# A change to a kernel

A Trainium2 kernel in Tile. Each change is traced through the code before it is run; then its result is given, and at the end why.

## The inputs

From the reference program:

~~~python
D_MODEL = 1024
BATCH = 1
SEQ = 512
DEPTH = 2
GRID_W = 64
CTX_LEN = 256
HEAD_DIM = 64
MIX_HALF = D_MODEL // 2
N_MOD = 9
D_FF = ((8 * D_MODEL // 3 + 127) // 128) * 128
EPS = 1e-6
ROPE_THETA = 10000.0
NEG = -1e30
N_EVEN = (DEPTH + 1) // 2
N_ODD = DEPTH // 2
A_HEADS = MIX_HALF // HEAD_DIM
A_KV_HEADS = A_HEADS // 4
WINDOW = 128
A_BLOCK = 128
A_W = A_HEADS * HEAD_DIM
A_KV = A_KV_HEADS * HEAD_DIM
B_GROUPS = MIX_HALF // HEAD_DIM
B_CHUNK = 128
B_W = B_GROUPS * HEAD_DIM
EVEN_SPLIT = [A_W, A_W + A_KV, A_W + 2 * A_KV, A_W + 2 * A_KV + B_W]
EVEN_IN = A_W + 2 * A_KV + 2 * B_W
EVEN_MIX = A_W + B_W
POOL_WINDOWS = (2, 4, 8, 16)
C_GROUPS = len(POOL_WINDOWS)
C_W = MIX_HALF
C_GROUP_W = C_W // C_GROUPS
D_HEADS = MIX_HALF // HEAD_DIM
D_W = D_HEADS * HEAD_DIM
NA_ROWS = 8
NA_COLS = 16
ODD_SPLIT = [C_W, C_W + D_W, C_W + 2 * D_W]
ODD_IN = C_W + 3 * D_W
ODD_MIX = C_W + D_W
kernel_name = 'hybrid_dit_prefix_trunk'
_drawn_inputs = setup_inputs
def setup_inputs(seed: int = 0) -> dict:
    key = jax.random.key(seed)
    ks = jax.random.split(key, 24)
    f32 = jnp.float32
    def nrm(k, shape, sd):
        return jax.random.normal(k, shape, f32) * sd
    d = D_MODEL
    return {
        'x': nrm(ks[0], (BATCH, SEQ, d), 1.0),
        'c': nrm(ks[1], (BATCH, d), 1.0),
        'ctx': nrm(ks[2], (BATCH, CTX_LEN, d), 1.0),
        'c_ctx': nrm(ks[3], (d,), 1.0),
        'ada_w': nrm(ks[4], (DEPTH, d, N_MOD * d), 0.5 * d ** -0.5),
        'ada_b': nrm(ks[5], (DEPTH, N_MOD * d), 0.02),
        'norm_g': 1.0 + nrm(ks[6], (DEPTH, 3, d), 0.05),
        'ffn_w_gu': nrm(ks[7], (DEPTH, 2, d, 2 * D_FF), d ** -0.5),
        'ffn_w_down': nrm(ks[8], (DEPTH, 2, D_FF, d), D_FF ** -0.5),
        'ev_w_in': nrm(ks[9], (N_EVEN, d, EVEN_IN), d ** -0.5),
        'ev_w_out': nrm(ks[10], (N_EVEN, EVEN_MIX, d), EVEN_MIX ** -0.5),
        'a_q_gain': 1.0 + nrm(ks[11], (N_EVEN, HEAD_DIM), 0.05),
        'a_k_gain': 1.0 + nrm(ks[12], (N_EVEN, HEAD_DIM), 0.05),
        'a_sink': nrm(ks[13], (N_EVEN, A_HEADS), 0.5),
        'b_v_gain': 1.0 + nrm(ks[14], (N_EVEN, B_W), 0.05),
        'b_ws': nrm(ks[15], (N_EVEN, B_GROUPS, B_CHUNK, B_CHUNK), B_CHUNK ** -0.5),
        'b_bias': 1.0 + nrm(ks[16], (N_EVEN, B_GROUPS, B_CHUNK), 0.1),
        'od_w_in': nrm(ks[17], (N_ODD, d, ODD_IN), d ** -0.5),
        'od_w_out': nrm(ks[18], (N_ODD, ODD_MIX, d), ODD_MIX ** -0.5),
        'c_w_pool': nrm(ks[19], (N_ODD, C_GROUPS, C_GROUP_W, C_GROUP_W), C_GROUP_W ** -0.5),
        'c_scale': 1.0 + nrm(ks[20], (N_ODD, C_W), 0.1),
        'd_q_gain': 1.0 + nrm(ks[21], (N_ODD, HEAD_DIM), 0.05),
        'd_k_gain': 1.0 + nrm(ks[22], (N_ODD, HEAD_DIM), 0.05),
        'd_rpb': nrm(ks[23], (N_ODD, D_HEADS, 2 * NA_ROWS - 1, 2 * NA_COLS - 1), 0.5),
    }
def setup_inputs(seed=0):
    import zlib
    import numpy as np
    out = dict(_drawn_inputs(seed))
    spreads = {}
    factors = {'ctx': 3.138,
     'a_q_gain': 8.0,
     'a_k_gain': 8.0,
     'a_sink': 8.0,
     'b_v_gain': 8.0,
     'b_bias': 3.708,
     'c_scale': 3.056,
     'd_q_gain': 8.0,
     'd_k_gain': 8.0,
     'd_rpb': 8.0}
    for name, (base, spread) in spreads.items():
        noise = np.random.default_rng([zlib.crc32(name.encode()), seed]).standard_normal(out[name].shape)
        drawn = base * np.exp(spread * noise) if base else spread * noise
        out[name] = jnp.asarray(drawn.astype(out[name].dtype))
    for name, factor in factors.items():
        out[name] = (out[name] * factor).astype(out[name].dtype)
    return out
~~~

## The kernel

This version passes the check below. Parts that the changes do not touch are left out, as marked.

~~~python
from contextlib import ExitStack
import numpy as np
import concourse.bass as bass
import concourse.tile as tile
# ... lines 5 to 10 stand in the diff
D = 1024
KC = 8
TX = 512
TC = 256
T = TX + TC
FF = 2816
NFF = FF // 128
EPS = 1e-6
NEG = -1e30
XG = (0, TX, 0)
CG = (TX, TC, 1)
X0 = (0, 256, 0)
X1 = (256, 256, 0)
KSTART = (0, 8, 24, 32)
POOL_W = (2, 4, 8, 16)
ADA_GAP = 2500.0
LEADS = [400.0, 600.0]
C_ID, C_MASK, C_COS, C_SIN, C_COL, C_INV, C_END = 0, 128, 384, 896, 1408, 1504, 1568
def shape_constants():
    c = np.zeros((128, C_END), np.float32)
    p = np.arange(128)
    c[:, C_ID:C_ID + 128] = np.eye(128, dtype=np.float32)
    kk = np.arange(128)
    c[:, C_MASK:C_MASK + 128] = np.where(kk[None, :] >= p[:, None], 0.0, NEG)
    c[:, C_MASK + 128:C_MASK + 256] = np.where(kk[None, :] <= p[:, None], 0.0, NEG)
# ... lines 36 to 42 left out
    for i, m in enumerate((0, 1, 3)):
        qc = 16 * m + cq
        qs = np.clip(qc - 8, 0, 48)
        kc = KSTART[m] + np.arange(32)
        ok = (kc[None, :] >= qs[:, None]) & (kc[None, :] < qs[:, None] + 16)
        c[:, C_COL + 32 * i:C_COL + 32 * i + 32] = np.where(ok, 0.0, NEG)
    for g, w in enumerate(POOL_W):
# ... lines 50 to 54 left out
class Machine:
# ... lines 56 to 65 left out
    def free(ap):
        n = 1
        for _, k in ap.ap[1:]:
            n *= k
        return n
    def rows(self, ap):
        name = ap.tensor.name
        if name not in self.mem:
            rows, key = [], getattr(ap.tensor, "cap_key", None)
            if key is not None:
                past = self.past.setdefault(key, [])
                bufs = ap.tensor.tag_meta.bufs or 1
                if len(past) >= bufs:
                    rows.append([0, 1 << 30, 0, 128, 0.0, "", self.last(past[-bufs])])
                past.append(name)
            self.mem[name] = rows
        if ap.space != bass.MemoryType.SB:
            return self.mem[name], (0, 1 << 30, 0, 128)
        step, parts = ap.ap[0]
        p0, lo = divmod(ap.offset, step) if step else (0, ap.offset)
        hi = lo + 1
        for st, n in ap.ap[1:]:
            if st > 0:
                hi += st * (n - 1)
            else:
                lo += st * (n - 1)
        return self.mem[name], (lo, hi, p0, p0 + parts)
# ... lines 93 to 98 left out
    def after(self, reads, writes, eng=None):
        t = 0.0
        for ap, w in [(a, False) for a in reads] + [(a, True) for a in writes]:
            rows, (lo, hi, p0, p1) = self.rows(ap)
# ... lines 103 to 168 left out
class Sched:
# ... lines 170 to 178 left out
    def now(self):
        return self.m.t["pe"]
    def at(self, reads=(), writes=(), slack=0.0, eng=None, lead=0.0):
        return lambda: max(self.m.after(reads, writes) - slack, self.m.t[eng] - lead if eng else 0.0)
# ... lines 183 to 192 left out
    def add(self, lane, gen, cond=0.0):
        if not self.lanes[lane]:
            self.ready[lane] = cond
        self.lanes[lane].append(gen)
        return gen
# ... lines 198 to 216 left out
        for _ in range(40):
# ... lines 218 to 238 left out
        for _ in range(20000):
# ... lines 240 to 245 left out
    def done(self, gen):
        return not any(gen in q for q in self.lanes.values())
EV_PLAN = ["k,v,q0", "bv0", "q1", "bu0", "q2", "bv1", "bu1", "q3", "bv2", "o:g0,g1", "bu2", "bv3", "bu3", "o:a1,a2",
           "x:g3,a0", "x:g2,a3", "c:g3,a0", "c:g2,a3"]
OD_PLAN = ["k0,v0,q0", "q1", "v1", "k1", "k2", "v2", "q2", "k3", "p0", "q3", "p1", "p2", "v3", "o:p0,p1", "p3", "o:a0,a1",
           "0:a2,p2", "0:a3,p3", "1:a2,p2", "1:a3,p3"]
def trunk(ctx, tc, t, out, stop=None, dbg=None):
    nc = Machine(tc.nc)
    sch = Sched(nc)
    const = ctx.enter_context(tc.tile_pool(name="const", bufs=1))
    main = ctx.enter_context(tc.tile_pool(name="main", bufs=1))
    rawp = ctx.enter_context(tc.tile_pool(name="rawp", bufs=3))
    small = ctx.enter_context(tc.tile_pool(name="small", bufs=4))
    psp = ctx.enter_context(tc.tile_pool(name="psp", bufs=1, space=bass.MemoryType.PSUM))
    dramp = ctx.enter_context(tc.tile_pool(name="dramp", bufs=1, space=bass.MemoryType.DRAM))
    ident = const.tile([128, 128], F32, name="ident")
# ... lines 262 to 266 left out
    st = const.tile([128, KC, 32], F32, name="st")
# ... lines 268 to 270 left out
    bank_c = psp.tile([128, 512], F32, name="bank_c")
    bank_d = psp.tile([128, 512], F32, name="bank_d")
# ... lines 273 to 275 left out
    def copy(out, in_):
        if max(nc.t["act"], sch.now) + 300.0 < max(nc.t["dve"], sch.now):
            nc.scalar.copy(out, in_)
        else:
            nc.vector.tensor_copy(out, in_)
# ... lines 281 to 288 left out
        sch.later(sch.at([hi], slack=100.0, eng="dve", lead=300.0), lambda: nc.vector.tensor_sub(lo, src, hi.bitcast(F32)))
# ... lines 290 to 350 left out
    def cols_unit(w, c0):
        src = w[:, c0:c0 + 128].rearrange("(k p) f -> p k f", p=128)
        return [(lambda r: r.rearrange("p (k f) -> p k f", k=KC), src)]
    def cols2_unit(w, c0, c1):
        u = []
        for i, c in enumerate((c0, c1)):
            src = w[:, c:c + 64].rearrange("(k p) f -> p k f", p=128)
# ... lines 358 to 364 left out
    def ffn_plan(both, first=False):
# ... lines 366 to 377 left out
    def ffn_units(li, fi, both=True):
        gu, dn = t["ffn_w_gu"][li, fi], t["ffn_w_down"][li, fi]
        for kind, i in ffn_plan(both, (li, fi) == (0, 0)):
# ... lines 381 to 422 left out
    def chain(ps, w, grp):
        t0, n, _ = grp
        for k in range(KC):
            sch.wait_for(lambda: all(zdone[x] > k for x in zkeys(grp)))
# ... lines 427 to 434 left out
    def out_block(slots, units, li, vec, groups, banks, final=None, release=True, quiet=False, ready=None):
        nb, step = len(slots), len(banks) - 1
# ... lines 437 to 533 left out
    class Norm:
# ... lines 535 to 575 left out
        def wait(self, grp):
            sch.wait_for(lambda: sch.done(self.jobs[grp[0]]))
# ... lines 578 to 641 left out
    def ffn(pool, gb, li, fi, groups, final, early=None, gated=None):
        gate = 2 if fi == 0 else 8
        slots, everything = [], []
        def room(kind, grp):
            t0, n, _ = grp
# ... lines 647 to 649 left out
        def gu(c, wg, wu, grp, rooms=None):
# ... lines 651 to 654 left out
            t0, n, _ = grp
# ... lines 656 to 666 left out
        both, kept, cd = len(groups) == 2, {}, (bank_c, bank_d)
# ... lines 668 to 670 left out
        for kind, i in plan:
# ... lines 672 to 691 left out
            else:
                if gated is not None:
                    sch.wait_for(lambda: sch.done(gated))
# ... lines 695 to 716 left out
    def ffn_alloc(pool):
        def alloc(kind, grp, k=0):
            t0, n, _ = grp
# ... lines 720 to 727 left out
    def ffn_psum(name):
        pp = pool.enter_context(tc.tile_pool(name=name, bufs=1, space=bass.MemoryType.PSUM))
        return [pp.tile([128, 512], F32, name=f"gb{i}") for i in range(4)]
    def ffn_rooms():
        return {0: (bank_e, bank_f[:, 0:16]), 512: (gb[3], bank_f[:, 16:32])}
    with tc.manual_schedule():
        cst = t["consts"]
# ... lines 735 to 747 left out
        def load_x(i):
            src = t["x"][0, 128 * i:128 * i + 128, :] if i < 4 else t["ctx"][0, 128 * i - TX:128 * i - TX + 128, :]
# ... lines 750 to 763 left out
        for i, nm in enumerate(("a_q_gain", "a_k_gain", "d_q_gain", "d_k_gain")):
# ... lines 765 to 815 left out
        def first_mods():
            for k in range(KC):
# ... lines 818 to 831 left out
                two = bank_f[:, 256:384].rearrange("p (s b q) -> p s b q", s=2, b=2)[:, :, :, 0:2]
# ... lines 833 to 836 left out
                nc.vector.tensor_tensor(out=mods[0][:, 0:2, k], in0=two[:, :, 1], in1=half, op=ALU.add)
                m = mods[0][:, 1, k]
                nc.vector.scalar_tensor_tensor(out=m, in0=m, scalar=1.0, in1=vt[:, V_NG + k:V_NG + k + 1].to_broadcast([128, 2]),
                                               op0=ALU.add, op1=ALU.mult)
                there[0] = k + 1
            ada.fill()
        def more_loads():
            for i in range(7, 2 * KC):
                if i < 13:
                    while entered[0] <= i - 7:
                        yield 50.0
                    yield sch.at([], [xt[:, i - 7]])
                else:
                    while used[0] <= i - 9:
# ... lines 851 to 854 left out
        def first_alloc(kind, grp, k=0):
# ... lines 856 to 860 left out
        def enter_group(grp, tiles, rb):
            for i in tiles:
                yield from enter(i)
                entered[0] = i + 1
            a, b = tiles[0], tiles[-1] + 1
            yield sch.at([ss[:, a:b]], slack=100.0)
# ... lines 867 to 870 left out
            yield from modulate(0, 0, grp, r0[:, a:b], rb, first_alloc, there)
# ... lines 872 to 876 left out
        rooms = {(0, 0): (gb[0], gb[1]), (0, TX): (gb[2][:, 0:TC], gb[3][:, 0:TC]),
                 (1, 0): (bank_c, bank_d), (1, TX): (bank_e[:, 0:TC], bank_f[:, 0:TC])}
        def side_by_side(gu):
            sums = [[0, c, i, grp, rooms[c, grp[0]][i]] for c in range(2) for grp in (XG, CG) for i in range(2)]
            ws, ends = [], {}
            while sums:
# ... lines 883 to 885 left out
                best, when = None, sch.now + 500.0
                for x in sums:
                    k, c, i, (t0, n, _), ps = x
                    if zdone[t0] > k and len(ws) > 2 * c + i and (ps.tensor.name != bank_f.tensor.name or there[0] == KC):
                        at = max(sch.now, nc.after([zl[:, k, t0:t0 + n], ws[2 * c + i][1]], [ps] if k == 0 else [], "pe"))
                        if best is None or (at, c, k) < (when, best[1], best[0]):
                            best, when = x, at
                if best is None or when > sch.now:
                    nc.t["pe"] = max(sch.now + 20.0, min([when] + [sch.when(x) for x in sch.lanes if sch.lanes[x]] + [f() for f, _ in sch.late]))
                    continue
                k, c, i, (t0, n, _), ps = best
# ... lines 897 to 902 left out
                if best[0] == KC:
                    sums.remove(best)
                    for key in ((c, t0), (c, i, "w")):
                        ends[key] = ends.get(key, 0) + 1
                    if ends[c, i, "w"] == 2:
                        stream.release(ws[2 * c + i])
                    if ends[c, t0] == 2:
                        sch.flush()
                        gu(c, None, None, best[3], rooms[c, t0])
            return 2
        n1 = Norm(0, 3, ffn_alloc(fp), ffn_rooms())
        ffn(fp, gb, 0, 0, [XG, CG], n1, side_by_side, gated)
        if stop == "ffn00":
            n1.wait(XG)
            n1.wait(CG)
            dump_h()
            pool.close()
            return
        kvq = [stream.take() for _ in range(3)]
        for room, w in zip((bank_c, bank_d, bank_e), kvq):
            chain(room, w, XG)
        n1.wait(CG)
        pool.close()
# ... lines 926 to 940 stand in the diff
            nc.sync.dma_start(out=gbias[64 * hf:64 * hf + 64], in_=bsrc)
        slots = [mp.tile([128, 2, T], F32R, name=f"ms{i}") for i in range(4)]
# ... lines 943 to 949 stand in the diff
                return mp.tile([128, TX + 16], F32, tag=tag, name=tag)[:, 0:n]
            return mp.tile([128, n], F32, tag=tag, name=tag, bufs=bufs)
        used, BUFS = {}, {"rwx": 3, "rwc": 3, "gvx": 1, "gvc": 1, "gux": 1, "guc": 1}
        def claim(tag, n):
            sch.wait_for(lambda: used.get(tag, 0) < BUFS[tag])
            used[tag] = used.get(tag, 0) + 1
            return tmp(tag, n, BUFS[tag])
        def give(tag):
            used[tag] -= 1
        def kind_of(grp):
            return "x" if grp[1] == TX else "c"
        def proj(w, groups, after, release=True, rooms=(bank_c, bank_d)):
            for grp in groups:
                ps = soonest(rooms, grp[1])
# ... lines 964 to 967 left out
        M = bank_e
        def gate(before):
            while before is not None and before not in done:
                yield 200.0
        def headnorm(raw, grp, gain, dst, rope, before=None):
            t0, n, _ = grp
            nt = n // 128
            sq = tmp("w1")[:, :n]
            yield sch.at([raw], slack=200.0)
            nc.scalar.activation(out=sq, in_=raw, func=ACTF.Square)
            yield sch.at([sq], [M])
            for i in range(nt):
                nc.tensor.matmul(M[:, 2 * i:2 * i + 2], sq[:, 128 * i:128 * i + 128], blk2, start=True, stop=True)
            r = small.tile([128, 16], F32, tag="r", name="r")
            rstd(r[:, :2 * nt], M[:, 0:2 * nt], 2 * nt)
            yield sch.at([r[:, :2 * nt]], slack=100.0, eng="dve", lead=500.0)
            rbc = tmp("w1")
            nc.vector.tensor_copy(rbc[:, :n].rearrange("p (a b) -> p a b", b=64),
                                  r[:, :2 * nt].rearrange("p (a o) -> p a o", o=1).to_broadcast([128, 2 * nt, 64]))
            yield sch.at([rbc[:, :n]], [M])
            for i in range(nt):
                nc.tensor.transpose(M[:, 128 * i:128 * i + 128], rbc[:, 128 * i:128 * i + 128], ident)
            qn = tmp("w2")[:, :n]
            nc.vector.scalar_tensor_tensor(out=qn, in0=raw, scalar=vt[:, gain:gain + 1], in1=M[:, :n],
                                           op0=ALU.mult, op1=ALU.mult)
            give("rw" + kind_of(grp))
            if rope:
                sw = tmp("w1")
                nc.vector.stream_shuffle(sw, qn, [i ^ 16 for i in range(32)])
                nc.gpsimd.tensor_tensor(out=qn, in0=qn, in1=cos, op=ALU.mult)
                nc.vector.tensor_tensor(out=sw, in0=sw, in1=sin, op=ALU.mult)
                yield sch.at([qn], slack=100.0)
                nc.vector.tensor_tensor(out=qn, in0=qn, in1=sw, op=ALU.add)
            yield from gate(before)
            copy(dst[:, 0, t0:t0 + n], qn)
            yield sch.at([dst[:, 0, t0:t0 + n]], slack=100.0)
            nc.vector.tensor_sub(dst[:, 1, t0:t0 + n], qn, dst[:, 0, t0:t0 + n].bitcast(F32))
        def vtrans(raw, grp):
            t0, n, _ = grp
            nt = n // 128
            yield sch.at([raw], [M])
            for i in range(nt):
                nc.tensor.transpose(M[:, 128 * i:128 * i + 128], raw[:, 128 * i:128 * i + 128], ident)
# ... lines 1011 to 1087 stand in the diff
                    nc.scalar.copy(hi, PV[:, :n])
                    yield sch.at([hi], slack=100.0)
                    nc.vector.tensor_sub(lo, PV[:, :n], hi.bitcast(F32))
                    if kind == "x":
                        done.add("a%d" % j)
            prev = None
            for it in [(j, k, i) for j in range(4) for k, m in (("c", 2), ("x", 4)) for i in range(m)]:
                if it[1:] == ("c", 0) and not all(g in done for g in ("k", "v", "q%d" % it[0])):
                    if prev:
                        yield from output(prev)
# ... lines 1098 to 1113 stand in the diff
        def spatial(grp, j):
            t0, n, _ = grp
            nt = n // 128
            gu, gv = [gates[x, j, t0] for x in "uv"]
            if n == TX:
                for x in "vu":
                    for g in (0, TX):
                        nc.scalar.activation(out=gates[x, j, g], in_=gates[x, j, g], func=ACTF.Gelu_apprx_tanh)
                wsn = tmp("w5")[:, 0:256].rearrange("p (g i) -> p g i", g=2)
                nc.sync.dma_start(out=wsn, in_=t["b_ws"][0, 2 * j:2 * j + 2].rearrange("g i k -> i g k"))
                yield sch.at([wsn], [M])
                for g in range(2):
                    nc.tensor.transpose(M[:, 128 * g:128 * g + 128], wsn[:, g], ident)
                nc.vector.tensor_copy(wsT, M[:, 0:256].rearrange("p (g i) -> p g i", g=2))
            yield sch.at([gv], [M])
            for i in range(nt):
                nc.tensor.transpose(M[:, 128 * i:128 * i + 128], gv[:, 128 * i:128 * i + 128], ident)
            sq = tmp("w4")[:, :n]
            nat = tmp("w5")[:, :n]
            nc.vector.tensor_copy(nat, M[:, :n])
            yield sch.at([nat], slack=200.0)
            nc.scalar.activation(out=sq, in_=nat, func=ACTF.Square)
            yield sch.at([sq], slack=100.0)
            e = small.tile([128, 16], F32, tag="ms", name="ms")
            nc.vector.tensor_reduce(out=e[:, :2 * nt], in_=sq.rearrange("p (a b) -> p a b", b=64), axis=AXX, op=ALU.add)
            r = small.tile([128, 16], F32, tag="r", name="r")
            rstd(r[:, :2 * nt], e[:, :2 * nt], 2 * nt, 1.0 / 64)
            nrm = tmp("w4")[:, :n]
            nc.gpsimd.tensor_tensor(out=nrm.rearrange("p (a b) -> p a b", b=64), in0=nat.rearrange("p (a b) -> p a b", b=64),
                                    in1=r[:, :2 * nt].rearrange("p (a o) -> p a o", o=1).to_broadcast([128, 2 * nt, 64]),
                                    op=ALU.mult)
            give("gv" + kind_of(grp))
            yield sch.at([nrm, wsT], [M])
            for i in range(nt):
                for g in range(2):
                    nc.tensor.matmul(M[64 * g:64 * g + 64, 128 * i:128 * i + 128],
                                     nrm[:, 128 * i + 64 * g:128 * i + 64 * g + 64], wsT[:, g], start=True, stop=True)
            mx = tmp("w5")[:, :n]
            nc.vector.scalar_tensor_tensor(out=mx.rearrange("p (a b) -> p a b", b=128),
                                           in0=M[:, :n].rearrange("p (a b) -> p a b", b=128),
                                           scalar=vt[:, V_BV + j:V_BV + j + 1],
                                           in1=gbias[:, j:j + 1].to_broadcast([128, nt, 128]), op0=ALU.mult, op1=ALU.add)
            gm = tmp("w4")[:, :n]
            nc.gpsimd.tensor_tensor(out=gm, in0=mx, in1=gu, op=ALU.mult)
            give("gu" + kind_of(grp))
            if n == TX:
                while not free:
                    yield 300.0
                held["g%d" % j] = free.pop()
            slot = held["g%d" % j]
            yield sch.at([gm], slack=200.0)
            copy(slot[:, 0, t0:t0 + n], gm)
            yield sch.at([slot[:, 0, t0:t0 + n]], slack=100.0)
            nc.vector.tensor_sub(slot[:, 1, t0:t0 + n], gm, slot[:, 0, t0:t0 + n].bitcast(F32))
        free, held, gates = list(slots), {}, {}
        flipw, pshape, sqtag = [0], (641, 2), ("w4",)
        even, pens = True, {0: "cos", TX: "sin"}
        def mix_alloc(kind, grp, k=0):
            n = grp[1]
            x = "x" if n == TX else "c"
            if kind == "u":
                return (tmp("w2") if k % 3 == 2 else tmp("p", *pshape))[:, 0:n]
            if kind == "rs":
                return tmp("rw" + x, n, BUFS["rw" + x])
            if kind == "pen":
                return (tmp(pens[grp[0]]) if even else tmp(pens[grp[0]], 384, 2))[:, 0:n]
            if kind == "q":
                return tmp("w1")[:, 0:n]
            if kind == "sq":
                flipw[0] ^= 1
                return (tmp("w5") if flipw[0] else tmp(*sqtag))[:, 0:n]
            return tmp("rw" + x, n, BUFS["rw" + x]) if kind == "acc" else tmp("gv" + x, n)
        n2 = Norm(0, 6, mix_alloc, {0: (bank_e, bank_f[:, 0:16]), 512: (bank_f[:, 256:512], bank_f[:, 16:32])})
        def until(names):
            sch.wait_for(lambda: all(x in done for x in names))
# ... lines 1189 to 1195 stand in the diff
                nc.scalar.copy(r, ps)
            return after
        def vkeep(ps, grp):
            raw = claim("rw" + kind_of(grp), grp[1])
            nc.scalar.copy(raw, ps)
            gen = vtrans(raw, grp)
            sch.add("g", mark("v", gen) if grp == CG else gen)
        def hkeep(name, gain, dst, before=None):
            def after(ps, grp):
                raw = claim("rw" + kind_of(grp), grp[1])
                nc.scalar.copy(raw, ps)
                gen = headnorm(raw, grp, gain, dst, grp == XG, before)
                sch.add("b", mark(name, gen) if grp == CG else gen)
            return after
        sch.add("a", attention())
        ends = [[s for s in EV_PLAN if s[:2] == x][-1] for x in ("x:", "c:")]
        last = [s for s in EV_PLAN if s[1:2] != ":"][-1]
        for s in EV_PLAN:
            if s == "k,v,q0":
                ak, aq = hkeep("k", V_AK, khl), hkeep("q0", V_AQ, qhl[0])
                aq(bank_e, XG)
                ak(bank_c, XG)
                vkeep(bank_d, XG)
                for w, after in zip(kvq, (ak, vkeep, aq)):
                    proj(w, (CG,), after, rooms=(bank_f, bank_c, bank_d))
            elif s[0] == "q":
                j = int(s[1])
                proj(stream.take(), (XG, CG), hkeep(s, V_AQ, qhl[j % 2], "a%d" % (j - 2) if j >= 2 else None))
# ... lines 1224 to 1230 left out
            else:
                parts = s[2:].split(",")
                until(parts[:-1])
                sch.wait_for(lambda: parts[-1] in held)
                if s[0] != "c":
                    us = {x: stream.take() for x in parts} if s[0] == "o" else {**us, **{x: stream.take() for x in parts}}
                grps = {"o": (XG, CG), "x": (XG,), "c": (CG,)}[s[0]]
                out_block([held[x] for x in parts], [us[x] for x in parts], 0, 5, grps,
                          LAST[s[0]] if s in ends else (bank_c, bank_d), n2 if s in ends else None, s[0] != "x",
                          ready=lambda: until(parts))
                if s[0] != "x":
                    free.extend(held.pop(x) for x in parts)
# ... lines 1243 to 1275 left out
        kvq = [stream.take() for _ in range(3)]
        for room, w in zip((bank_c, bank_d, bank_e), kvq):
# ... lines 1278 to 1281 left out
        mp = pool.enter_context(tc.tile_pool(name="odd", bufs=1))
        pp = pool.enter_context(tc.tile_pool(name="oddps", bufs=1, space=bass.MemoryType.PSUM))
        Sx = [pp.tile([128, 512], F32, name=f"Sx{i}") for i in range(2)]
        TBx = [pp.tile([128, 512], F32, name=f"TB{i}") for i in range(2)]
        cmask = mp.tile([128, 3, 32], F32, name="cmask")
        cinv = mp.tile([128, 4, 16], F32, name="cinv")
        nc.sync.dma_start(out=cmask, in_=cst[:, C_COL:C_COL + 96].rearrange("p (a b) -> p a b", a=3))
        nc.sync.dma_start(out=cinv, in_=cst[:, C_INV:C_INV + 64].rearrange("p (a b) -> p a b", a=4))
        rpad = tmp("w4", 64)[0:120]
# ... lines 1291 to 1295 left out
        slots = [mp.tile([128, 2, TX], F32R, name=f"os{i}") for i in range(4)]
        khl = [mp.tile([128, 2, T], F32R, name=f"okhl{i}") for i in range(2)]
        qhl = [mp.tile([128, 2, TX], F32R, name=f"oqhl{i}") for i in range(2)]
        vnat = [mp.tile([128, 9, 128], F32, name=f"ovnat{i}") for i in range(2)]
        pT = mp.tile([128, 2, 512], F32, name="opT")
        bfull = [mp.tile([128, 512], F32, name=f"bfull{i}") for i in range(2)]
        for b in bfull:
            nc.gpsimd.memset(b, 0.0)
        xpad = mp.tile([128, TX + 16], F32, name="xpad")
        nc.gpsimd.memset(xpad, 0.0)
        VT0 = (0, 64, 128, 192, 256, 320, 384)
        PV, M = bank_f, bank_e
# ... lines 1308 to 1312 left out
        def keep2(ps, grp, kind):
            n = grp[1]
            r = claim("rw" + kind_of(grp), n)
            if n == TX:
                c = 16 if kind == "q" else 8
                nc.scalar.copy(r.rearrange("p (m r c) -> p m r c", r=8, c=c), permuted(ps, kind))
            else:
                nc.scalar.copy(r, ps)
            return r
        def vtrans2(raw, grp, vn, before):
            t0, n, _ = grp
            yield from gate(before)
            starts = VT0 if n == TX else (0, 128)
            b0 = 0 if n == TX else 7
            for a in range(0, len(starts), 4):
                yield sch.at([raw], [M])
                ss_ = starts[a:a + 4]
                for i, k0 in enumerate(ss_):
                    nc.tensor.transpose(M[:, 128 * i:128 * i + 128], raw[:, k0:k0 + 128], ident)
                if a + 4 >= len(starts):
# ... lines 1333 to 1339 stand in the diff
                for r in range(8):
                    src = bass.AP(tensor=rflat.tensor, offset=rflat.offset + (2 * j + s) * 960 + 64 * r,
                                  ap=[[1, 16], [64, 8], [1, 48]])
                    nc.sync.dma_start(out=wide[j, s][16 * r:16 * r + 16], in_=src)
        def attention2():
            def bias(j, m, s):
                off = KSTART[m] - 16 * m + 16
                o = bfull[s][:, 0:256].rearrange("p (b r c) -> p r b c", b=4, r=8)
                i0 = wide[j, s][:, :, off:off + 32].rearrange("p r (b c) -> p r b c", b=4)
                i1 = cmask[:, (0, 1, 1, 2)[m]:(0, 1, 1, 2)[m] + 1].rearrange("p o (b c) -> p o b c", b=4)
                nc.gpsimd.tensor_tensor(out=o, in0=i0, in1=i1.to_broadcast([128, 8, 4, 8]), op=ALU.add)
            def scores(j, m):
                q, k_ = qhl[j % 2], khl[j % 2]
                for o, kk in ((0, 8 * KSTART[m]), (256, TX)):
                    for qa, ka in ((0, 0), (0, 1), (1, 0)):
                        for s in range(2):
                            rows = slice(64 * s, 64 * s + 64)
                            nc.tensor.matmul(Sx[s][:, o:o + 256], q[rows, qa, 128 * m:128 * m + 128], k_[rows, ka, kk:kk + 256],
                                             start=(qa + ka == 0), stop=(qa == 1))
                for s in range(2):
                    sch.add("st"[s], softmax(j, m, s))
# ... lines 1361 to 1370 stand in the diff
                den = small.tile([128, 1], F32, tag="den", name="den")
                nc.scalar.activation(out=p, in_=p, func=ACTF.Exp, bias=nm, accum_out=den)
                if m < 3:
                    bias(j, m + 1, s)
                yield sch.at([den], slack=100.0)
                rd = small.tile([128, 1], F32, tag="rd", name="rd")
                nc.vector.reciprocal(out=rd, in_=den)
                nc.gpsimd.tensor_scalar(out=p, in0=p, scalar1=rd, scalar2=1.0, op0=ALU.mult, op1=ALU.mult)
# ... lines 1379 to 1384 stand in the diff
                if s == 0:
                    nc.scalar.copy(pT[:, s], TB)
                else:
                    nc.vector.tensor_copy(pT[:, s], TB)
            def values(j, m):
                vn = vnat[j % 2]
                kt = [VT0.index(8 * KSTART[m]), VT0.index(8 * KSTART[m] + 128), 7, 8]
                for k, tile_ in enumerate(kt):
                    for s in range(2):
                        nc.tensor.matmul(PV[64 * s:64 * s + 64, 128 * m:128 * m + 128], vn[:, tile_, 64 * s:64 * s + 64],
                                         pT[:, s, 128 * k:128 * k + 128], start=(k == 0), stop=(k == 3))
                    yield 0.0
            prev = None
            for it in [(j, m) for j in range(4) for m in range(4)] + [None]:
                if it and it[1] == 0:
                    while not all(x + str(it[0]) in done for x in "kvq"):
                        yield 300.0
                    if 0 < it[0] < 3:
# ... lines 1403 to 1417 stand in the diff
                    if prev[1] == 3:
                        while not free:
                            yield 300.0
                        slot = free.pop()
                        name = "a%d" % prev[0]
                        held[name] = slot
                        pv = PV.rearrange("p (m r c) -> p m r c", m=4, r=8)
                        dst = [permuted(slot[:, i], "q") for i in range(2)]
                        nc.scalar.copy(dst[0], pv)
                        yield sch.at([slot[:, 0]], slack=100.0)
                        nc.vector.tensor_tensor(out=dst[1], in0=pv, in1=dst[0].bitcast(F32), op=ALU.subtract)
                        done.add(name)
                prev = it
        def pooling(j, ps, name):
            w = POOL_W[j]
            wr = tmp("wpr", 128)
            nc.sync.dma_start(out=wr, in_=t["c_w_pool"][0, j])
            wh = mp.tile([128, 2, 128], F32R, tag="wph", name="wph")
            L = TX + 16
            src, step = xpad, 1
            while step < w:
                nx = tmp("w5" if step in (2, 8) else "w3", L)
                nc.gpsimd.tensor_tensor(out=nx[:, 0:L - 2 * step + 1], in0=src[:, 0:L - 2 * step + 1],
                                        in1=src[:, step:L - step + 1], op=ALU.add)
                src, step = nx, 2 * step
            yield sch.at([src], slack=200.0)
            s0 = 8 - w // 2
            y = tmp("w4")
            nc.vector.scalar_tensor_tensor(out=y, in0=src[:, s0:s0 + TX], scalar=1.0 / w, in1=xpad[:, 8:8 + TX],
                                           op0=ALU.mult, op1=ALU.subtract)
            e = small.tile([128, 16], F32, tag="edge", name="edge")
            for a, o in ((0, 0), (8, TX - 8)):
                nc.vector.tensor_tensor(out=e[:, a:a + 8], in0=src[:, s0 + o:s0 + o + 8], in1=cinv[:, j, a:a + 8], op=ALU.mult)
                nc.vector.tensor_sub(y[:, o:o + 8], e[:, a:a + 8], xpad[:, 8 + o:16 + o])
            while not free:
                yield 500.0
            pl = held[name] = free.pop()
            copy(wh[:, 0], wr)
            copy(pl[:, 0], y)
            done.add("x%d" % j)
            yield sch.at([wh[:, 0], pl[:, 0]], slack=100.0)
            nc.vector.tensor_sub(wh[:, 1], wr, wh[:, 0].bitcast(F32))
            nc.vector.tensor_sub(pl[:, 1], y, pl[:, 0].bitcast(F32))
            yield sch.at([wh, pl], [M])
            for wa, pa in ((0, 0), (0, 1), (1, 0)):
                nc.tensor.matmul(M, wh[:, wa], pl[:, pa], start=(wa + pa == 0), stop=(wa == 1))
            cs = vt[:, V_CS + j:V_CS + j + 1]
            nc.scalar.activation(out=pl[:, 0], in_=M, func=ACTF.Copy, scale=cs)
            nc.vector.scalar_tensor_tensor(out=pl[:, 1], in0=M, scalar=cs, in1=pl[:, 0].bitcast(F32),
                                           op0=ALU.mult, op1=ALU.subtract)
        free, held = list(slots), {}
# ... lines 1469 to 1473 left out
        def vkeep2(j):
            def after(ps, grp):
                gen = vtrans2(keep2(ps, grp, "k"), grp, vnat[j % 2], before(j))
# ... lines 1477 to 1484 left out
        def enter_pool(j):
            def after(ps, grp):
                if j > 0:
                    until(["x%d" % (j - 1)])
                nc.scalar.copy(xpad[:, 8:8 + TX], ps)
                sch.add("g", mark("p%d" % j, pooling(j, ps, "p%d" % j)))
            return after
        LAST = {"0": (bank_c, bank_d, Sx[0], Sx[1]), "1": (Sx[0], Sx[1])}
# ... lines 1493 to 1495 left out
        ends = [[s for s in OD_PLAN if s[:2] == x][-1] for x in ("0:", "1:")]
        last = [s for s in OD_PLAN if s[1:2] != ":"][-1]
        for s in OD_PLAN:
            if s == "k0,v0,q0":
                ak, av = hkeep2("k0", V_DK, khl[0], "k", CG), vkeep2(0)
                hkeep2("q0", V_DQ, qhl[0], "q", XG)(bank_e, XG)
                ak(bank_c, XG)
                av(bank_d, XG)
                stream.release(kvq[2])
                for w, after in zip(kvq, (ak, av)):
                    proj(w, (CG,), after, rooms=(bank_f, bank_c, bank_d))
            elif s[1] == ":":
                parts = s[2:].split(",")
                until(parts[:-1])
                sch.wait_for(lambda: parts[-1] in held)
# ... lines 1511 to 1573 left out
~~~

## The check

Each version is built for the chip and then run in the instruction-level simulator with its race detector on. The run must end, and the outputs must be finite and agree with the reference within bounds. A version can fail by a data race, a semaphore race, a deadlock, NaN or inf, wrong values, a read of memory that it has not written, or a refusal by the build. The simulator fills memory that was never written with NaN and refuses most reads of bytes that still belong to an earlier tile. Tile gives a tile its slot at its first write; tiles of one tag take their slots in the order in which the code first writes them, while other ready work may be reordered; a deadlock over slots is found when the kernel is built. The race detector takes semaphore waits and drains, with what follows from them, as order. Queue order serves between TensorE's matmuls and transposes, except in the row-tile case below; on another engine it does not order a compute instruction's write after an earlier compute instruction's read, whatever the distance. It also counts as data races, when nothing orders them, two engines on one PSUM bank and 32-partition quadrant, reads included; two matmuls from different row tiles of one tiling mode into one bank and quadrant; and two Pool instructions in which different Q7 cores both read or both write the same 16 partitions, the cores being counted from each operand's start partition. A wait on an engine's compute instruction covers its earlier compute instructions. Most reads of SBUF or PSUM bytes last written under another tensor's name are refused, padding included.

## Change 1, to the kernel above

~~~diff
--- before.py
+++ after.py
@@ -5,6 +5,7 @@
 from concourse import mybir
 F32 = mybir.dt.float32
 F32R = mybir.dt.float32r
+BF16 = mybir.dt.bfloat16
 ACTF = mybir.ActivationFunctionType
 ALU = mybir.AluOpType
 AXX = mybir.AxisListType.X
@@ -926,15 +927,20 @@
         pool = ctx.enter_context(ExitStack())
         mp = pool.enter_context(tc.tile_pool(name="even", bufs=1))
         pp = pool.enter_context(tc.tile_pool(name="evenps", bufs=1, space=bass.MemoryType.PSUM))
-        Sx = [pp.tile([128, 1024], F32, name=f"S{i}") for i in range(2)]
+        S = pp.tile([128, 1536], F32, name="S")
+        TB = pp.tile([128, 512], F32, name="TBe")
         cos = mp.tile([128, TX], F32, name="cos")
         sin = mp.tile([128, TX], F32, name="sin")
-        wmask = mp.tile([128, 2, 128], F32, name="wmask")
+        wmask = mp.tile([128, 2, 128], BF16, name="wmask")
+        eye = mp.tile([128, 128], BF16, name="eye")
         sink = mp.tile([128, 8], F32, name="sink")
         gbias = mp.tile([128, 4, 128], F32, name="gbias")
         nc.sync.dma_start(out=cos, in_=cst[:, C_COS:C_COS + TX])
         nc.sync.dma_start(out=sin, in_=cst[:, C_SIN:C_SIN + TX])
-        nc.sync.dma_start(out=wmask, in_=cst[:, C_MASK:C_MASK + 256].rearrange("p (a b) -> p a b", a=2))
+        mraw = mp.tile([128, TX + 16], F32, tag="w5", name="mraw")[:, 0:256]
+        nc.sync.dma_start(out=mraw, in_=cst[:, C_MASK:C_MASK + 256])
+        nc.gpsimd.tensor_copy(wmask, mraw.rearrange("p (a b) -> p a b", a=2))
+        nc.gpsimd.tensor_copy(eye, ident)
         nc.sync.dma_start(out=sink, in_=t["a_sink"].to_broadcast([128, 8]))
         for hf in range(2):
             bsrc = t["b_bias"][0].rearrange("(j g) i -> g j i", g=2)[hf:hf + 1].to_broadcast([64, 4, 128])
@@ -943,7 +949,6 @@
         khl = mp.tile([128, 2, T], F32R, name="khl")
         qhl = [mp.tile([128, 2, T], F32R, name=f"qhl{i}") for i in range(2)]
         vnat = mp.tile([128, 6, 128], F32, name="vnat")
-        pT = mp.tile([128, 2, 640], F32, name="pT")
         tb = {}
         def tmp(tag, n=TX, bufs=1):
             if tag[0] == "w" and tag[1:].isdigit():
@@ -1011,77 +1016,96 @@
             give("rw" + kind_of(grp))
             nc.vector.tensor_copy(vnat[:, t0 // 128:(t0 + n) // 128], M[:, :n].rearrange("p (a b) -> p a b", b=128))
         PV = bank_f
-        done, pt = set(), {}
+        done, pt, live, read = set(), {}, [0], set()
         def attention():
+            def local(it):
+                j, kind, i = it
+                return list(range(max(i - 1, 0), min(i + 1, 3) + 1)) if kind == "x" else []
+            def region(it, s):
+                if it[1] == "c":
+                    return (256, 512) if s == 0 else (768, 1024)
+                nl = 128 * len(local(it))
+                return (512 - nl, 768) if s == 0 else (768, 1024 + nl)
+            def keys(it, s):
+                return local(it) + [4, 5] if s == 0 else [4, 5] + local(it)
             def scores(it):
                 j, kind, i = it
                 q = qhl[j % 2]
                 qs = slice(128 * i, 128 * i + 128) if kind == "x" else slice(TX + 128 * i, TX + 128 * i + 128)
-                k0, k1 = (max(i - 1, 0), min(i + 1, 3)) if kind == "x" else (0, -1)
-                nl = 128 * (k1 - k0 + 1)
-                parts = [(512 - nl, nl, 128 * k0)] if nl else []
-                for o, n, kk in parts + [(512, TC, TX)]:
+                lo = local(it)
+                if lo:
+                    n, kk = 128 * len(lo), 128 * lo[0]
+                    turns = (((0, 512 - n, n, kk), (1, 768, TC, TX)), ((1, 1024, n, kk), (0, 512, TC, TX)))
+                else:
+                    turns = (((0, 256, TC, TX), (1, 768, TC, TX)),)
+                for two in turns:
                     for qa, ka in ((0, 0), (0, 1), (1, 0)):
-                        for s in range(2):
+                        for s, o, n, kk in two:
                             rows = slice(64 * s, 64 * s + 64)
-                            nc.tensor.matmul(Sx[s][:, o:o + n], q[rows, qa, qs], khl[rows, ka, kk:kk + n],
-                                             start=(qa + ka == 0), stop=(qa == 1))
+                            nc.tensor.matmul(S[:, o:o + n], q[rows, qa, qs], khl[rows, ka, kk:kk + n],
+                                             start=(qa + ka == 0), stop=(qa == 1 and kk == TX))
+                    ends = [(b, x) for b, x in ((it[2] - 1, 0), (it[2] + 1, 1)) if b in lo]
+                    for b, x in ends:
+                        c = two[0][1] + 128 * lo.index(b)
+                        nc.tensor.matmul(S[:, c:c + 128], eye, wmask[:, x], start=False, stop=((b, x) == ends[-1]))
                 for s in range(2):
-                    sch.add("st"[s], softmax(it, s, nl))
-            def softmax(it, s, nl):
-                j, kind, i = it
-                S = Sx[s]
-                hd = j + 4 * s
+                    sch.add("st"[s], softmax(it, s))
+            def softmax(it, s):
+                hd = it[0] + 4 * s
+                a, b = region(it, s)
+                w = b - a
                 yield sch.at([S], slack=100.0)
-                nc.vector.tensor_copy(S[:, 768:769], sink[:, hd:hd + 1])
-                if kind == "x":
-                    a, b = (0 if i > 0 else 1), (2 if i < 3 else 1)
-                    o = (512 - nl) if i > 0 else 384
-                    if b - a == 2:
-                        reg = S[:, o:o + 384].rearrange("p (a b) -> p a b", a=3)[:, 0::2]
-                    else:
-                        reg = S[:, o:o + 128].rearrange("p (a b) -> p a b", a=1)
-                    nc.vector.tensor_tensor(out=reg, in0=reg, in1=wmask[:, a:b], op=ALU.add)
-                w = nl + TC
-                src = S[:, 512 - nl:769]
+                b, e = (a, b + 1) if s else (a - 1, b)
+                at = e - 1 if s else b
+                nc.vector.tensor_copy(S[:, at:at + 1], sink[:, hd:hd + 1])
                 nm = small.tile([128, 1], F32, tag="nm", name="nm")
-                nc.vector.tensor_reduce(out=nm, in_=src, axis=AXX, op=ALU.max, negate=True)
+                nc.vector.tensor_reduce(out=nm, in_=S[:, b:e], axis=AXX, op=ALU.max, negate=True)
+                while live[0] == 2:
+                    yield 100.0
+                live[0] += 1
                 yield sch.at([nm], slack=100.0)
                 p = tmp("p", 641, 2)
                 den = small.tile([128, 1], F32, tag="den", name="den")
-                nc.scalar.activation(out=p[:, 0:w + 1], in_=src, func=ACTF.Exp, bias=nm, accum_out=den)
+                nc.scalar.activation(out=p[:, 0:w + 1], in_=S[:, b:e], func=ACTF.Exp, bias=nm, accum_out=den)
+                read.add((it, s))
+                p = p[:, 0:w] if s else p[:, 1:w + 1]
                 yield sch.at([den], slack=100.0)
                 rd = small.tile([128, 1], F32, tag="rd", name="rd")
                 nc.vector.reciprocal(out=rd, in_=den)
-                nc.gpsimd.tensor_scalar(out=p[:, 0:w], in0=p[:, 0:w], scalar1=rd, scalar2=1.0, op0=ALU.mult, op1=ALU.mult)
-                pt[it, s] = (p, w)
-            def flip(it, s):
-                p, w = pt.pop((it, s))
-                TB = Sx[s]
-                for k in range(w // 128):
-                    nc.tensor.transpose(TB[:, 128 * k:128 * k + 128], p[:, 128 * k:128 * k + 128], ident)
-                if s == 0:
-                    nc.scalar.copy(pT[:, s, :w], TB[:, :w])
-                else:
-                    nc.vector.tensor_copy(pT[:, s, :w], TB[:, :w])
-            def values(it):
-                j, kind, i = it
-                kt = [4, 5]
-                if kind == "x":
-                    kt = list(range(max(i - 1, 0), min(i + 1, 3) + 1)) + kt
-                for k, tile_ in enumerate(kt):
-                    for s in range(2):
-                        nc.tensor.matmul(PV[64 * s:64 * s + 64, 128 * i:128 * i + 128], vnat[:, tile_, 64 * s:64 * s + 64],
-                                         pT[:, s, 128 * k:128 * k + 128], start=(k == 0), stop=(k == len(kt) - 1))
-                    yield 0.0
+                nc.gpsimd.tensor_scalar(out=p, in0=p, scalar1=rd, scalar2=1.0, op0=ALU.mult, op1=ALU.mult)
+                pt[it, s] = p
+            def flip(it, pT):
+                blocks = [(s, k) for s in range(2) for k in range(len(keys(it, s)))]
+                for r in range(0, len(blocks), 4):
+                    four = blocks[r:r + 4]
+                    while not all((it, s) in pt for s, _ in four):
+                        yield 100.0
+                    n = 128 * len(four)
+                    yield sch.at([pt[it, s][:, 128 * k:128 * k + 128] for s, k in four], [TB, pT[:, 128 * r:128 * r + n]])
+                    for x, (s, k) in enumerate(four):
+                        nc.tensor.transpose(TB[:, 128 * x:128 * x + 128], pt[it, s][:, 128 * k:128 * k + 128], ident)
+                    if max(nc.t["act"], sch.now) > max(nc.t["dve"], sch.now) + 100.0:
+                        nc.vector.tensor_copy(pT[:, 128 * r:128 * r + n], TB[:, 0:n])
+                    else:
+                        nc.scalar.copy(pT[:, 128 * r:128 * r + n], TB[:, 0:n])
+                for s in range(2):
+                    pt.pop((it, s))
+                    live[0] -= 1
             def output(it):
                 j, kind, i = it
+                pT = tmp("pT", 1280)
+                yield from flip(it, pT)
                 if (kind, i) == ("c", 1):
                     while not free:
                         yield 300.0
                     held["a%d" % j] = free.pop()
-                yield sch.at([pT], [PV])
-                yield from values(it)
+                nb = len(keys(it, 0))
+                yield sch.at([pT[:, 0:256 * nb]], [PV])
+                for k in range(nb):
+                    for s in range(2):
+                        nc.tensor.matmul(PV[64 * s:64 * s + 64, 128 * i:128 * i + 128], vnat[:, keys(it, s)[k], 64 * s:64 * s + 64],
+                                         pT[:, 128 * (nb * s + k):128 * (nb * s + k) + 128], start=(k == 0), stop=(k == nb - 1))
+                    yield 0.0
                 if (kind, i) in (("c", 1), ("x", 3)):
                     t0, n, _ = CG if kind == "c" else XG
                     hi, lo = [held["a%d" % j][:, x, t0:t0 + n] for x in range(2)]
@@ -1098,16 +1122,12 @@
                         prev = None
                     while not all(g in done for g in ("k", "v", "q%d" % it[0])):
                         yield 300.0
-                yield sch.at([qhl[it[0] % 2], khl], Sx)
+                while prev and not all((prev, s) in read for s in range(2)):
+                    yield 100.0
+                yield sch.at([qhl[it[0] % 2], khl], [S])
                 scores(it)
                 if prev:
                     yield from output(prev)
-                for s in range(2):
-                    while (it, s) not in pt:
-                        yield 100.0
-                    w = pt[it, s][1]
-                    yield sch.at([pt[it, s][0][:, :w]], [Sx[s], pT[:, s, :w]])
-                    flip(it, s)
                 prev = it
             yield from output(prev)
         wsT = mp.tile([128, 2, 128], F32, name="wsT")
@@ -1189,7 +1209,7 @@
         def mark(name, gen):
             yield from gen
             done.add(name)
-        LAST = {"x": (bank_c, bank_d, Sx[0][:, 0:512], Sx[1][:, 0:512]), "c": (Sx[0][:, 0:512], Sx[1][:, 0:512])}
+        LAST = {"x": (bank_c, bank_d, S[:, 0:512]), "c": (S[:, 512:1024], TB)}
         def gate_part(s):
             def after(ps, grp):
                 r = gates[s[1], int(s[2]), grp[0]] = claim("g" + s[1] + kind_of(grp), grp[1])
@@ -1333,7 +1353,7 @@
                     give("rw" + kind_of(grp))
                 nc.vector.tensor_copy(vn[:, b0 + a:b0 + a + len(ss_)],
                                       M[:, :128 * len(ss_)].rearrange("p (a b) -> p a b", b=128))
-        done, pt, wide = set(), {}, {}
+        done, pt, wide, live, read = set(), {}, {}, [0], set()
         def load_bias(j):
             for s in range(2):
                 wide[j, s] = tmp("wide%d" % s, 384, 2).rearrange("p (r j) -> p r j", r=8)
@@ -1361,10 +1381,15 @@
             def softmax(j, m, s):
                 S = Sx[s]
                 yield sch.at([S, bfull[s]], slack=100.0)
+                while live[0] == 2:
+                    yield 100.0
+                live[0] += 1
+                yield sch.at([S, bfull[s]], slack=100.0)
                 p = tmp("p", TX, 2)
                 mx = small.tile([128, 1], F32, tag="mx", name="mx")
                 nc.vector.tensor_tensor_reduce(out=p, in0=S, in1=bfull[s], scale=1.0, scalar=-3.0e38,
                                                op0=ALU.add, op1=ALU.max, accum_out=mx)
+                read.add((j, m, s))
                 nm = small.tile([128, 1], F32, tag="nm", name="nm")
                 nc.vector.tensor_scalar_mul(nm, mx, -1.0)
                 yield sch.at([nm], slack=100.0)
@@ -1379,6 +1404,7 @@
                 pt[j, m, s] = p
             def flip(j, m, s):
                 p = pt.pop((j, m, s))
+                live[0] -= 1
                 TB = TBx[s]
                 for k in range(4):
                     nc.tensor.transpose(TB[:, 128 * k:128 * k + 128], p[:, 128 * k:128 * k + 128], ident)
@@ -1403,15 +1429,17 @@
                         load_bias(it[0] + 1)
                     for s in range(2):
                         bias(*it, s)
+                while prev and not all((*prev, s) in read for s in range(2)):
+                    yield 100.0
+                if it is not None:
+                    yield sch.at([qhl[it[0] % 2], khl[it[0] % 2]], Sx)
+                    scores(*it)
                 for s in range(2):
                     if prev is not None:
                         while (*prev, s) not in pt:
                             yield 100.0
                         yield sch.at([pt[(*prev, s)]], [TBx[s], pT[:, s]])
                         flip(*prev, s)
-                if it is not None:
-                    yield sch.at([qhl[it[0] % 2], khl[it[0] % 2]], Sx)
-                    scores(*it)
                 if prev is not None:
                     yield sch.at([pT], [PV])
                     yield from values(*prev)
~~~

### Trace

1. The hunks in order.
 - `BF16` alias is added.
 - Even setup: the two 2-bank tiles `Sx` become `S` [128,1536] (3 banks) plus `TB` (1 bank). `wmask` becomes bf16, `eye` is new, and `mraw` borrows tag `w5`. The fixed `pT` goes.
 - `attention`: new layout in `S`, masks added by matmul, counter `live`, set `read`, paired transposes through `TB`, and `pT` from tag `pT`. The wait ahead of `scores(it)` now sits on `read`; `flip` still waits on `pt`.
 - `LAST` names `S` and `TB`.
 - Odd block: `live` and `read` in `softmax` and `flip`, with `scores(*it)` moved ahead of the flips.

2. Space. PSUM: four 2 KiB banks in `psp` (c to f), and 3+1 in `evenps` against 2+2 before, so 8 in all. SBUF: `pT` is 1280 floats before and after; `wmask` falls from 1024 to 512 bytes and `eye` adds 256. No growth.

3. Setup writers. `mraw` has the [128, TX+16] shape that `tmp("w5")` uses. Its columns 0:256 are written by the DMA, then read by `nc.gpsimd.tensor_copy(wmask, ...)`. The next `w5` tile waits for that reader. `eye` is copied from `ident`. All are SBUF operands, legal for Pool, and every operand starts at partition 0, so each core keeps its own 16 partitions. -1e30 lies in bf16 range.

4. Layout of `scores`, x, i=0: `lo`=[0,1], n=256. Turn 1: s=0 local at 256:512 (bank 0), s=1 context at 768:1024 (bank 1). Turn 2: s=1 local at 1024:1280 (bank 2), s=0 context at 512:768 (bank 1). For i=1, n=384: 128:512 and 1024:1408. For i=3, `lo`=[2,3], as wide as i=0. For c: 256:512 and 768:1024. No matmul crosses a bank.

5. Do accumulation groups break each other? In turn 2 the s=0 context matmul with `start=True` clears the bits of all of bank 1, which holds s=1's context sums. The Trainium skill's PSUM page says that only bits are cleared, not data, and that group already ended in turn 1 with `qa == 1 and kk == TX`. The mask matmul uses `start=False` in bank 0 or 2, whose last `start=True` was the local group itself, so the bits are set and it adds. Its column is `two[0][1] + 128 * lo.index(b)`: i=1, b=0 gives 128 with `wmask[:, 0]`; b=2 gives 384 with `wmask[:, 1]`. The old code masked the same blocks. eyeᵀ·wmask is wmask, and 0·(-1e30) stays zero.

6. Do row tiles meet in bank 1? Turn 1 writes it from rows 64-127, turn 2 from rows 0-63, in the same quadrants. Between them stand the mask matmuls with K=128, which occupy all rows. `ends` is never empty for x: i=0 has b=1, i=3 has b=2. The mask matmul shares rows with both sides, so queue order runs from the s=1 matmul to the mask and from the mask to the s=0 matmul; the tensor-engine page says MATMULs start and complete in program order. Within one turn the two row tiles are in different banks. For c they are in banks 0 and 1. Across trips the next scores wait on the readers of the banks, which come after the earlier matmuls.

7. `softmax` columns. s=0: (a-1, b), sink at a-1: 127 for i=1, 255 for c. s=1: (a, b+1), sink at 1408 for i=1, 1024 for c. No sink column is inside the other head's region, and DVE writes each before the reduce. The exp gives w+1 values; s=0 keeps `p[:, 1:w + 1]`, s=1 `p[:, 0:w]`; `den` covers the sink. Right values.

8. Bank 1 is read by ACT (exp of s=0) and by DVE (reduce of s=1). Does that collide? Both go through one tensor `S`, and Tile serialises two engines in one bank of a tensor, which the split into two tensors would not have given here.

9. Overwriting `S`. `while prev and not all((prev, s) in read ...)` holds `scores(it)` until both exps of prev are issued, so the dependencies see reads before writes. Where `prev = None`, `output(prev)` had to find `pt`, later still than `read`.

10. Slots of `p` (2). Trip 1 takes both and `live`=2. Trip 2 issues scores; its softmaxes park at `while live[0] == 2`; `output(prev)` flips and drops `live` to 0; they proceed. Trip 3's scores wait for their `read`, which needs no further flip. The last `output(prev)` needs only `pt`. No cycle. `live` is taken before the `yield` and the tile, so both lanes cannot pass with one slot left.

11. `flip`: nb=5 gives 10 blocks, rounds of 4, 4, 2; the last fills `pT` up to 1280. c gives 4 blocks, one round. `keys` follows the columns: s=0 local then 4,5; s=1 4,5 then local. `output` reads `pT[:, 128*(nb*s+k)]`, all written. `pT` has one slot; its earlier readers are already issued when the next tile is first written. Pairs in `PV` are split by column quadrants as before.

12. `LAST`: x uses banks c, d and `S[:, 0:512]`; c uses `S[:, 512:1024]` and `TB`, different banks. When `out_block` first touches the third bank relative to `ready` is in lines left out. `step` becomes 2, which suggests two blocks ahead in c and d, but that is not shown.

13. Odd. `scores(*it)` now precedes the flips; the `read` wait covers `Sx`, and transposes go to separate `TBx`. `live` falls by one per flip, after which one softmax enters; each lane's slot is free by the transposes issued there. The old order had no cycle added: trip n's read needs the flips of trip n-1, already issued.

14. `bias(*it, s)` for m=0 stands ahead of the `read` wait: can bias(1,0) overwrite `bfull` before softmax(0,3,s) reads it? softmax(0,3) is freed by flip(0,2,s) and polls in 100 ns. bias(0,3,s) precedes the `tensor_scalar` on Pool that the flip waited for, so its second `sch.at` is met at once. `attention2` must first wait for the `pT` copies of 512 columns and go through four value steps. The margin is timing, not a lock, yet the printed waits favour the read.

15. Names: `live`, `read`, `done`, `pt` are rebound for the odd block after even attention has ended. Odd `S` and `TB` are local.

16. Weighing. No certain fault. The riskiest new access is bank 1 of `S` written from both row tiles, closed by the K=128 mask matmul with `eye` between the turns. The remaining doubt is step 14's timing and the hidden `out_block`. The forecast is a pass.

Verdict before the run: it passes the check (chance of passing: 71 in 100).

### Result

The version failed with a data race.

~~~text
PsumBankConflict: PSUM bank conflict (core 0): PE WRITE(S_5093) and the earlier PE WRITE(S_5093) both use PSUM bank 5, partitions 0-31, and nothing orders them: the earlier instruction is PE instruction #3865 and engine PE is only synchronized with PE instructions through #3832. PSUM collision: two Tensor Engine matmuls from different row tiles (stationary operands at SBUF partitions 64 and 0, tiling mode 64x128) write the same PSUM bank quadrant (partitions 0-127 and 0-127) without ordering. The PE array runs different row tiles of one tiling mode concurrently; on trn2 this is NRT error 1004 (PSUM_COLLISION) at 4 or more fp32 columns per matmul and silently wrong sums at 1-2 columns.
Prior Instruction I-5645 :  PE Matmult out=[dt.float32@S_5093_set+768:[[1536, 128], [1, 256]]] in=[dt.float32r@khl_5114_set+98816:[[1536, 64], [1, 256]], dt.float32r@qhl0_5115_set+99072:[[1536, 64], [1, 128]]] start_tensor_calc=False stop_tensor_calc=True tile_size=(64, 128) tile_position=(64, 0) 
Current Instruction I-5648 :  PE Matmult out=[dt.float32@S_5093_set+512:[[1536, 128], [1, 256]]] in=[dt.float32r@khl_5114_set+512:[[1536, 64], [1, 256]], dt.float32r@qhl0_5115_set:[[1536, 64], [1, 128]]] start_tensor_calc=True stop_tensor_calc=False tile_size=(64, 128) tile_position=(0, 0) 
~~~

## Trying a fix

The message names two writes of bank 1 of `S` (PSUM bank 5) with `j=0`, `kind="x"`, `i=0`. I-5645 writes 768:1024 from rows 64-127: the last s=1 context matmul of turn 1. I-5648 writes 512:768 from rows 0-63: the first s=0 context matmul of turn 2. The change's shared context bank and its `turns` bring them together. The mask matmul between them brings no wait on I-5645, and PE is synchronized only through #3832, so queue order cannot join the two row tiles. Each head needs 640 columns, so three banks must share one. The repair supplies a wait through another engine after turn 1: a DVE copy from column 768 to 767, which turn 2 overwrites with `start=True`. The c trip has one turn; odd heads have separate `Sx` banks.

~~~diff
--- before.py
+++ after.py
@@ -1040,4 +1040,6 @@
                     turns = (((0, 256, TC, TX), (1, 768, TC, TX)),)
                 for two in turns:
+                    if two[0][0] == 1:
+                        nc.vector.tensor_copy(S[:, 767:768], S[:, 768:769])
                     for qa, ka in ((0, 0), (0, 1), (1, 0)):
                         for s, o, n, kk in two:
~~~

The copy reads column 768 after I-5645 and writes column 767 before I-5648, so both sides need a semaphore wait and the row tiles become ordered. Column 767 is replaced by the s=0 context sum, and DVE leaves the written-bits alone. No space is added, and both waits point backwards, so no cycle arises. Left are faults the stop may have hidden: the timing of odd `bias` against the last `softmax`, and the use of `LAST` in unprinted lines. Chance of passing: 70 in 100.

The patched version passed the check.

The pass confirms that the DVE copy orders the two row tiles in bank 1; the patched version was not run on a chip. It cures the fault and keeps the three-bank layout, but PE's turn 2 context writes must now wait for DVE. The message does not give `j=0`: `qhl[j % 2]` also uses `qhl0` for j=2.

## Why change 1 failed

The deciding rule is in the check and the message: queue order serves between TensorE's matmuls and transposes, except across row tiles of one tiling mode that write into one bank and quadrant. Before the change each head had its own `Sx[s]`, so no score bank was written from both row tiles. The run shows the checker's verdict; it does not show what a chip would do with the full-height K=128 matmul between the two row tiles.

The trace in hindsight. Step 6 reached the right pair and closed it wrongly. It quoted "MATMULs start and complete in program order" and argued that the mask matmul "shares rows with both sides, so queue order runs from the s=1 matmul to the mask and from the mask to the s=0 matmul". That chain was assumed. The check says queue order serves "except in the row-tile case below", and names no full-height matmul in between as a substitute for a wait. The tensor-engine page's order of starts and ends also comes with matmuls running concurrently, starting about 4 ns apart, so it did not settle separation in the bank.

Reading `turns` for waits as well as banks would have shown it: (1, 768) in turn 1 and (0, 512) in turn 2 fall in one bank, with no wait on the s=1 matmul. Step 16 repeats the false closure.

Step 14's doubt about `bfull` was left to timing. The patched version leaves that odd code as it was and passed, which bears out the timing in this run but supplies no lock.

To carry over. When matmuls from different row tiles of one tiling mode write into one PSUM tensor, list every bank and 32-partition quadrant each row tile writes and require a wait or an explicit drain between their writes to a shared one. Do not count an intervening full-height matmul as that order under this checker.
